# A change to a kernel

A Trainium2 kernel in Tile for eight cores. Each change is traced through the code before it is run; then its result is given, and at the end why.

## The inputs

From the reference program:

~~~python
D_MODEL = 1024
BATCH = 1
SEQ = 512
DEPTH = 1
DEC_BATCH = 1
DEC_SEQ = 256
PAST_LEN = 128
DA_HEADS = 4
DA_HEAD_DIM = 64
DA_V_DIM = 2 * DA_HEAD_DIM
DA_WIDTH = DA_HEADS * DA_V_DIM
Q_BLOCK = 128
T5_BUCKETS = 32
T5_MAX_DIST = 128
GRID_W = 64
NA_HEADS = 8
NA_HEAD_DIM = 64
NA_WIDTH = NA_HEADS * NA_HEAD_DIM
NA_ROWS_MAX = 8
NA_COLS = 16
SPLIT_SIZES = (
    DA_HEADS * 2 * DA_HEAD_DIM,
    DA_HEADS * 2 * DA_HEAD_DIM,
    DA_WIDTH,
    DA_WIDTH,
    NA_WIDTH,
    NA_WIDTH,
    NA_WIDTH,
    NA_WIDTH,
    2 * D_MODEL,
)
IN_WIDTH = 4 * DA_WIDTH + 4 * NA_WIDTH + 2 * D_MODEL
NORM_EPS = 1e-6
SUBLN_EPS = 1e-5
kernel_name = "gated_diffattn_natten_encoder"
_drawn_inputs = setup_float32
def setup_float32(seed: int = 0) -> dict:
    key = jax.random.key(0)
    ks = jax.random.split(key, 15)
    def nrm(k, shape, scale):
        return jax.random.normal(k, shape, jnp.float32) * scale
    return {
        "x_prompt": nrm(ks[0], (BATCH, SEQ, D_MODEL), 1.0),
        "x_sample": nrm(ks[1], (DEC_BATCH, DEC_SEQ, D_MODEL), 1.0),
        "t5_rel_bias": nrm(ks[2], (T5_BUCKETS, DA_HEADS), 0.5),
        "pre_norm_w": 1.0 + nrm(ks[3], (DEPTH, D_MODEL), 0.05),
        "post_norm_w": 1.0 + nrm(ks[4], (DEPTH, D_MODEL), 0.05),
        "w_in": nrm(ks[5], (DEPTH, D_MODEL, IN_WIDTH), D_MODEL ** -0.5),
        "lambda_q1": nrm(ks[6], (DEPTH, DA_HEAD_DIM), 0.1),
        "lambda_k1": nrm(ks[7], (DEPTH, DA_HEAD_DIM), 0.1),
        "lambda_q2": nrm(ks[8], (DEPTH, DA_HEAD_DIM), 0.1),
        "lambda_k2": nrm(ks[9], (DEPTH, DA_HEAD_DIM), 0.1),
        "subln_w": 1.0 + nrm(ks[10], (DEPTH, DA_V_DIM), 0.05),
        "na_rpb": nrm(ks[11], (DEPTH, NA_HEADS, 2 * NA_ROWS_MAX - 1, 2 * NA_COLS - 1), 0.5),
        "w_o_diff": nrm(ks[12], (DEPTH, DA_WIDTH, D_MODEL), DA_WIDTH ** -0.5),
        "w_o_na": nrm(ks[13], (DEPTH, NA_WIDTH, D_MODEL), NA_WIDTH ** -0.5),
        "w_out": nrm(ks[14], (DEPTH, D_MODEL, D_MODEL), D_MODEL ** -0.5),
    }
def setup_float32(seed=0):
    import zlib
    import numpy as np
    out = dict(_drawn_inputs(seed))
    spreads = {}
    factors = {'lambda_q1': 3.009, 'lambda_k2': 8.0}
    for name, (base, spread) in spreads.items():
        noise = np.random.default_rng([zlib.crc32(name.encode()), seed]).standard_normal(out[name].shape)
        drawn = base * np.exp(spread * noise) if base else spread * noise
        out[name] = jnp.asarray(drawn.astype(out[name].dtype))
    for name, factor in factors.items():
        out[name] = (out[name] * factor).astype(out[name].dtype)
    return out
def setup_inputs():
    return {k: jnp.asarray(v).astype(jnp.bfloat16) for k, v in setup_float32(0).items()}
~~~

## The kernel

This version passes the check below.

~~~python
import numpy as np
import ml_dtypes
import concourse.bass as bass
from concourse import mybir
from concourse.libnrt import PhysicalAddress, get_dma_mask_from_physical, logical_to_physical_core_id
F32 = mybir.dt.float32
BF16 = mybir.dt.bfloat16
ALU = mybir.AluOpType
ACTF = mybir.ActivationFunctionType
GROUPS = [list(range(8))]
NEG = -1.0e30
NORM_EPS = 1e-6
SUBLN_EPS = 1e-5
LAM_INIT = 0.2
def input_shard_spec():
    return {}
def _bucket_onehot():
    rel = np.arange(1024) - 511
    nb, max_exact = 16, 8
    ret = np.where(rel > 0, nb, 0)
    n = np.abs(rel)
    nf = np.maximum(n, 1).astype(np.float32)
    large = max_exact + (
        np.log(nf / np.float32(max_exact)) / np.float32(np.log(128 / max_exact)) * np.float32(nb - max_exact)
    ).astype(np.int32)
    large = np.minimum(large, nb - 1)
    bucket = ret + np.where(n < max_exact, n, large)
    return (bucket[None, :] == np.arange(32)[:, None]).astype(np.float32)
def _col_mask():
    cq = ((127 - np.arange(128)) % 64)[:, None]
    ck = np.arange(64)[None, :]
    start = np.clip(cq - 8, 0, 48)
    return np.where((ck >= start) & (ck < start + 16), 0.0, NEG).astype(np.float32)
def _constants():
    eye = np.eye(128, dtype=np.float32)
    onehot = _bucket_onehot().reshape(32, 4, 256).transpose(1, 0, 2).reshape(128, 256)
    blocks = np.repeat(np.eye(4, dtype=np.float32), 32, axis=0)
    return np.concatenate([eye, eye[::-1], _col_mask(), onehot, blocks], axis=1).astype(ml_dtypes.bfloat16)
def _selectors():
    rows = []
    for c in range(8):
        da = 1.0 if c < 4 else 0.0
        na = 1.0 - da
        rows.append([da, na, da / 128.0, da * SUBLN_EPS + na, 0.5 * (1.0 - LAM_INIT) * da, 0.5 * na, -LAM_INIT * da + na, 0.0])
    return np.array(rows, np.float32)
def kernel(tc, ins, outs):
    nc = tc.nc
    V, S, P, T, Y = nc.vector, nc.scalar, nc.gpsimd, nc.tensor, nc.sync
    xs = [ins["x_prompt"], ins["x_sample"]]
    w_in = ins["w_in"]
    const_d = nc.inline_tensor(_constants(), name="const_table")
    sel_d = nc.inline_tensor(_selectors(), name="core_sel")
    flat_d = nc.dram_tensor("flat_bias", [16, 1024], BF16)
    ET = mybir.EngineType
    with (
        tc.sbuf_pool(name="const", bufs=1) as cp,
        tc.sbuf_pool(name="work", bufs=3) as wp,
        tc.psum_pool(name="ps", bufs=1) as pp,
        tc.manual_schedule(engines={ET.PE, ET.SP, ET.Activation, ET.DVE, ET.Pool}),
    ):
        nbuf = {"s": 3, "p": 2, "f": 2, "m": 1}
        def psum(tag, name, shape=(128, 512), dtype=F32):
            return pp.tile(list(shape), dtype, tag=tag, name=name, bufs=nbuf[tag])
        every = cp.tile([128, 7, 1024], BF16, name="every")
        xt = [every[:, t, :] for t in range(6)]
        junkA = every[:, 6, :]
        wt = [cp.tile([128, 8, 128], BF16, name=f"wt{b}") for b in range(4)]
        wg = cp.tile([128, 8, 256], BF16, name="wg")
        def load_x(t, q):
            src = xs[0][0, t * 128:(t + 1) * 128, :] if t < 4 else xs[1][0, (t - 4) * 128:(t - 3) * 128, :]
            q.dma_start(out=xt[t], in_=src)
        def load_w(b, lo=0, hi=8):
            Y.dma_start(
                out=wt[b][:, lo:hi, :],
                in_=w_in[0, lo * 128:hi * 128, bass.ds(base + b * 512, 128)].rearrange("(k p) c -> p k c", p=128))
        ctab = cp.tile([128, 580], BF16, name="ctab")
        ident, aident, mask = ctab[:, 0:128], ctab[:, 128:256], ctab[:, 256:320]
        onehot, blocks = ctab[:, 320:576], ctab[:, 576:580]
        t5 = cp.tile([128, 4], BF16, name="t5")
        wrow = cp.tile([8, 128], BF16, name="wrow")
        srow = cp.tile([1, 128], BF16, name="srow")
        lam_in = cp.tile([128, 4, 64], BF16, name="lam_in")
        rp = cp.tile([8, 1024], BF16, name="rp")
        sel = cp.tile([128, 8], F32, name="sel")
        pid = Y.partition_id()
        base = (pid // 4) * 2048 + (pid % 4) * 128
        S.dma_start(out=ctab[:], in_=const_d[:, :])
        load_x(0, S)
        load_x(1, S)
        load_x(2, S)
        Y.dma_start(out=t5[:], in_=ins["t5_rel_bias"][:, :].unsqueeze(0).to_broadcast([4, 32, 4]))
        load_w(1, 0, 4)
        load_w(1, 4, 8)
        load_x(3, Y)
        load_w(0, 0, 4)
        warm = cp.tile([128, 512], BF16, name="warm")
        V.memset(rp[:], 0.0)
        V.memset(warm[:], 0.0)
        onecol = cp.tile([128, 1], BF16, name="onecol")
        V.memset(onecol[:], 1.0)
        vmask = cp.tile([128, 128], BF16, name="vmask")
        V.memset(vmask[:], 1.0)
        mhalf = cp.tile([128, 8], F32, name="mhalf")
        V.memset(mhalf[:], -0.5)
        P.dma_start(out=wrow[:], in_=ins["pre_norm_w"][0, :].rearrange("(k p) -> k p", p=128))
        P.dma_start(
            out=rp[:, 48:48 + 960].rearrange("h (r c) -> h r c", c=64)[:, :, 0:31],
            in_=ins["na_rpb"][0, :, :, :],
        )
        P.dma_start(out=srow[:], in_=ins["subln_w"][0:1, :])
        gpid = P.partition_id()
        P.dma_start(out=sel[:], in_=sel_d[bass.ds(gpid, 1), :].to_broadcast([128, 8]))
        for i, k in enumerate(["lambda_q1", "lambda_k1", "lambda_q2", "lambda_k2"]):
            P.dma_start(out=lam_in[:, i, :], in_=ins[k][0:1, :].to_broadcast([128, 64]))
        QT = cp.tile([128, 768], BF16, name="QT")
        wps = psum("m", "warm_ps")
        def warmup(n):
            for i in range(n):
                T.matmul(wps[:], warm[:, 0:128], warm[:], start=True, stop=True)
        warmup(6)
        identf = cp.tile([128, 128], F32, name="identf")
        V.tensor_copy(identf[:], ident)
        t5d = cp.tile([128, 32], BF16, name="t5d")
        wcolb = cp.tile([128, 8], BF16, name="wcolb")
        wcol = cp.tile([128, 8], F32, name="wcol")
        scol = cp.tile([128, 1], F32, name="scol")
        flat = cp.tile([32, 256], BF16, name="flat")
        E = [cp.tile([128, 896], BF16, name=f"E{m}") for m in range(2)]
        def make_wcol():
            wcol_ps = psum("f", "wcol_ps", (128, 1024), BF16)
            T.transpose(wcol_ps[:, 0:8], wrow[:, :], ident[0:8, 0:8])
            V.tensor_copy(wcolb[:], wcol_ps[:, 0:8])
            V.tensor_copy(wcol[:], wcol_ps[:, 0:8])
        def make_scol():
            scol_ps = psum("f", "scol_ps", (128, 1024), BF16)
            T.transpose(scol_ps[:, 0:1], srow[:, :], ident[0:1, 0:1])
            V.tensor_copy(scol[:], scol_ps[:, 0:1])
        def bias_t5():
            V.tensor_tensor(
                t5d[:].rearrange("p (j h m) -> p j h m", h=4, m=2),
                t5[:].unsqueeze(1).unsqueeze(3).to_broadcast([128, 4, 4, 2]),
                blocks.unsqueeze(2).unsqueeze(3).to_broadcast([128, 4, 4, 2]), ALU.mult)
        def bias_rows():
            fp = psum("f", "fp")
            T.matmul(fp[0:32, 0:256], t5d[:], onehot, start=True, stop=True)
            V.tensor_copy(flat[:], fp[0:32, 0:256])
            Y.dma_start(out=flat_d[0:8, :].rearrange("h (j c) -> j h c", j=4), in_=flat[:])
            Y.dma_start(out=flat_d[8:16, :], in_=rp[:])
        def rest_of_loads():
            load_w(0, 4, 8)
            load_x(4, Y)
            load_x(5, Y)
            for m in range(2):
                row = flat_d[bass.ds(pid * 2 + m, 1), :]
                Y.dma_start(out=E[m][:], in_=bass.AP(row.tensor, row.offset, [[1, 128], [1, 896]]))
            load_w(2)
            load_w(3)
            Y.dma_start(out=wg[:], in_=w_in[0, :, bass.ds(pid * 256 + 4096, 256)].rearrange("(k p) c -> p k c", p=128))
        def scale_w(eng, w, lo=0, hi=8):
            c = w.shape[2]
            eng.tensor_tensor(
                w[:, lo:hi, :], w[:, lo:hi, :], wcolb[:, lo:hi].unsqueeze(2).to_broadcast([128, hi - lo, c]), ALU.mult)
        isDA, isNA, msA, msB = sel[:, 0:1], sel[:, 1:2], sel[:, 2:3], sel[:, 3:4]
        hT = cp.tile([128, 8, 768], BF16, name="hT")
        ss = cp.tile([128, 6], F32, name="ss")
        rstd = cp.tile([128, 6], F32, name="rstd")
        junkV = cp.tile([128, 1024], BF16, name="junkV")
        Rb = cp.tile([128, 768], F32, name="Rb")
        tps = {}
        def xpose(t):
            g, i = t // 2, t % 2
            if g == 2:
                tps[t] = psum("pf"[i], "tp", (128, 8, 128), BF16)
                for kt in range(8):
                    T.transpose(tps[t][:, kt, :], xt[t][:, kt * 128:(kt + 1) * 128], ident)
                return
            if i == 0:
                tps[g] = [psum("sp"[h], "tp", (128, 4, 256), BF16) for h in range(2)]
            for kt in range(8):
                T.transpose(tps[g][kt // 4][:, kt % 4, i * 128:(i + 1) * 128], xt[t][:, kt * 128:(kt + 1) * 128], ident)
        def xevac_v(g):
            V.tensor_copy(hT[:, 0:4, g * 256:(g + 1) * 256], tps[g][0][:])
        def xevac_s(g):
            S.activation(hT[:, 4:8, g * 256:(g + 1) * 256], tps[g][1][:], ACTF.Copy)
        def xevac_all(t, eng):
            dst = hT[:, :, t * 128:(t + 1) * 128]
            if eng is S:
                S.activation(dst, tps[t][:], ACTF.Copy)
            else:
                V.tensor_copy(dst, tps[t][:])
        def xevac_tile(t, h, eng):
            src = tps[t // 2][h][:, :, (t % 2) * 128:(t % 2 + 1) * 128]
            dst = hT[:, 4 * h:4 * h + 4, t * 128:(t + 1) * 128]
            if eng is S:
                S.activation(dst, src, ACTF.Copy)
            else:
                V.tensor_copy(dst, src)
        def stat_s(t):
            S.activation(junkA, xt[t], ACTF.Square, accum_out=ss[:, t:t + 1])
        def stat_v(t):
            V.tensor_tensor_reduce(junkV[:], xt[t], xt[t], 1.0, 1024 * NORM_EPS, ALU.mult, ALU.add, ss[:, t:t + 1])
        def add_eps(lo, hi):
            P.tensor_scalar(ss[:, lo:hi], ss[:, lo:hi], 1024 * NORM_EPS, None, ALU.add)
        def rpow(g):
            sl = slice(2 * g, 2 * g + 2)
            P.tensor_tensor(rstd[:, sl], ss[:, sl], mhalf[:, 0:2], ALU.pow)
        rbs = {}
        def rb_mm(g):
            rbs[g] = psum("m", "rb", (128, 256))
            for i in range(2):
                T.transpose(
                    rbs[g][:, i * 128:(i + 1) * 128], rstd[:, 2 * g + i:2 * g + i + 1].to_broadcast([128, 128]), identf[:])
        def rb_cp(g):
            S.activation(Rb[:, g * 256:(g + 1) * 256], rbs[g][:], ACTF.Copy, scale=32.0)
        def bcast_rstd(g):
            rb_mm(g)
            rb_cp(g)
        def bcast_prompt():
            rb = psum("m", "rb")
            for t in range(4):
                T.transpose(rb[:, t * 128:(t + 1) * 128], rstd[:, t:t + 1].to_broadcast([128, 128]), identf[:])
            S.activation(Rb[:, 0:512], rb[:], ACTF.Copy, scale=32.0)
        KT = cp.tile([128, 768], BF16, name="KT")
        Vm = [[cp.tile([128, 2, 128], BF16, name=f"V{m}_{p}") for p in range(3)] for m in range(2)]
        zs = cp.tile([128, 768], BF16, name="zs")
        sg = [cp.tile([128, 8, 96], BF16, name=f"sg{i}") for i in range(2)]
        def proj(lhs, lo, n, mid=None, tag="f"):
            ps = psum(tag, "proj")
            for kt in range(8):
                if kt == 5 and mid:
                    mid()
                T.matmul(ps[:, 0:n], lhs(kt), hT[:, kt, lo:lo + n], start=kt == 0, stop=kt == 7)
            return ps
        def qproj(lo, n, mid=None, tag="f"):
            ps = proj(lambda kt: wt[0][:, kt, :], lo, n, mid, tag)
            def ev():
                V.scalar_tensor_tensor(
                    QT[:, lo:lo + n].rearrange("p (t q) -> p t q", q=128)[:, :, ::-1],
                    ps[:, 0:n].rearrange("p (t q) -> p t q", q=128), 0.125,
                    Rb[:, lo:lo + n].rearrange("p (t q) -> p t q", q=128), ALU.mult, ALU.mult)
            return [ev]
        def kmm(ps, lo, n, mid=None, at=5):
            for i in range(8):
                if i == at and mid:
                    mid()
                T.matmul(ps[:, lo:lo + n], wt[1][:, i, :], hT[:, i, lo:lo + n], start=i == 0, stop=i == 7)
        def kproj(lo, n, mid=None):
            ps = proj(lambda kt: wt[1][:, kt, :], lo, n, mid)
            return [lambda: V.tensor_tensor(KT[:, lo:lo + n], ps[:, 0:n], Rb[:, lo:lo + n], ALU.mult)]
        def vproj(p):
            ps = psum("f", "vps", (128, 2, 128))
            for i in range(2):
                t = 2 * p + i
                for kt in range(8):
                    T.matmul(ps[:, i, :], hT[:, kt, t * 128:(t + 1) * 128], wt[2][:, kt, :], start=kt == 0, stop=kt == 7)
            v0, v1 = Vm[0][p], Vm[1][p]
            def ev():
                V.scalar_tensor_tensor(
                    v0[:], ps[:], 32.0, rstd[:, 2 * p:2 * p + 2].unsqueeze(2).to_broadcast([128, 2, 128]), ALU.mult, ALU.mult)
                if p < 2:
                    masks()
            def masks():
                P.tensor_tensor(v1[:], v0[:], vmask[:].unsqueeze(1).to_broadcast([128, 2, 128]), ALU.mult)
                P.tensor_tensor(
                    v0[:, :, 64:128], v0[:, :, 64:128], vmask[:, 0:64].unsqueeze(1).to_broadcast([128, 2, 64]), ALU.mult)
            return [ev, masks] if p == 2 else [ev]
        def zproj(lo, n):
            ps = proj(lambda kt: wt[3][:, kt, :], lo, n)
            zf = wp.tile([128, 512], F32, name="zf", bufs=2)
            zt = wp.tile([128, 512], F32, name="zt", bufs=2)
            def ev():
                V.tensor_tensor(zf[:, 0:n], ps[:, 0:n], Rb[:, lo:lo + n], ALU.mult)
                S.activation(zt[:, 0:n], zf[:, 0:n], ACTF.Tanh, scale=0.5)
            return [ev, lambda: V.scalar_tensor_tensor(zs[:, lo:lo + n], zt[:, 0:n], 1.0, zf[:, 0:n], ALU.add, ALU.mult)]
        def gmm(ps, i, lo, n, ks):
            for kt in ks:
                T.matmul(ps[:, 0:n], wg[:, kt, i * 128:(i + 1) * 128], hT[:, kt, lo:lo + n], start=kt == 0, stop=kt == 7)
        def gev(ps, i, lo, n):
            ns = n // 64 if lo < 512 else 8
            gf = wp.tile([128, 512], F32, name="gf", bufs=3)
            gt = wp.tile([128, 512], F32, name="gt", bufs=3)
            dst = sg[i][:, lo // 64:lo // 64 + ns, 0:64] if lo < 512 else sg[i][:, :, 64:96]
            def ev():
                V.tensor_tensor(gf[:, 0:n], ps[:, 0:n], Rb[:, lo:lo + n], ALU.mult)
                S.activation(gt[:, 0:n], gf[:, 0:n], ACTF.Tanh, scale=0.5)
            def gate():
                P.tensor_scalar(dst, gt[:, 0:n].rearrange("p (s q) -> p s q", s=ns), 0.5, 0.5, ALU.mult, ALU.add)
            return [ev, gate]
        def gproj(i, lo, n):
            ps = psum("f", "proj")
            gmm(ps, i, lo, n, range(8))
            return gev(ps, i, lo, n)
        def now(stages):
            for f in stages:
                f()
        ozT = cp.tile([128, 8, 96], BF16, name="ozT")
        units = [(t, m) for t in range(6) for m in range(2)]
        state = {}
        PTs = {}
        def pe_s(u):
            t, m = units[u]
            k0, nk = (0, 512) if t < 4 else (512, 256)
            sp = psum("s", "sp")
            r = slice(64 * m, 64 * m + 64)
            T.matmul(sp[:, 0:nk], QT[r, t * 128:(t + 1) * 128], KT[r, k0:k0 + nk], start=True, stop=True)
            state[u] = sp
        def dve_max(u):
            t, m = units[u]
            nk = 512 if t < 4 else 256
            e0 = 384 - 128 * (t if t < 4 else t - 4)
            sp = state[u]
            nm = wp.tile([128, 1], F32, name="nm", bufs=5)
            V.tensor_tensor_reduce(sp[:, 0:nk], sp[:, 0:nk], E[m][:, e0:e0 + nk], -1.0, 3.0e38, ALU.add, ALU.min, nm[:])
            state[u] = (sp, nm)
        def act_exp(u):
            t, m = units[u]
            nk = 512 if t < 4 else 256
            sp, nm = state[u]
            pr = wp.tile([128, 512], BF16, name="pr", bufs=5)
            sm = wp.tile([128, 1], F32, name="sm", bufs=5)
            S.activation(pr[:, 0:nk], sp[:, 0:nk], ACTF.Exp, bias=nm[:], scale=-1.0, accum_out=sm[:])
            state[u] = (pr, sm)
        def dve_recip(u):
            pr, sm = state[u]
            rc = wp.tile([128, 1], F32, name="rc", bufs=5)
            V.reciprocal(rc[:], sm[:])
            state[u] = (pr, rc)
        def dve_diag(u):
            t, m = units[u]
            pr, rc = state[u]
            dg = wp.tile([128, 128], BF16, name="dg", bufs=5)
            P.tensor_tensor(dg[:], aid[m], rc[:].to_broadcast([128, 128]), ALU.mult)
            state[u] = (pr, dg)
        def pe_t(u):
            t, m = units[u]
            g, i = t // 2, t % 2
            pr, dg = state[u]
            if g not in PTs:
                PTs[g] = wp.tile([128, 2, 4, 256], BF16, name="PT", bufs=2)
            nkt = 4 if t < 4 else 2
            pt = psum("p", "pt", (128, 4, 128))
            for kt in range(nkt):
                T.matmul(pt[:, kt, :], pr[:, kt * 128:(kt + 1) * 128], dg[:], start=True, stop=True)
            state[u] = (pt, nkt, PTs[g][:, m, 0:nkt, i * 128:(i + 1) * 128])
        def ev_pt(u, eng):
            pt, nkt, dst = state.pop(u)
            if eng is S:
                S.activation(dst, pt[:, 0:nkt, :], ACTF.Copy)
            else:
                V.tensor_copy(dst, pt[:, 0:nkt, :])
        gstate = {}
        def pv(g):
            PT = PTs[g]
            nkt = 4 if g < 2 else 2
            kb = 0 if g < 2 else 4
            mt = psum("m" if g < 1 else "s", "op")
            op = mt[:, 0:256]
            for m in range(2):
                for kt in range(nkt):
                    T.matmul(op, Vm[m][(kb + kt) // 2][:, (kb + kt) % 2, :], PT[:, m, kt, :], start=m == 0 and kt == 0, stop=m == 1 and kt == nkt - 1)
            sq = wp.tile([128, 256], BF16, name="sq", bufs=2)
            S.activation(sq[:], op, ACTF.Square)
            gstate[g] = (mt, sq)
        def post1(g):
            post1_mm(g)
            post1_ev(g)
        def post1_mm(g):
            mt, sq = gstate[g]
            for i in range(2):
                T.matmul(mt[:, 256 + i:257 + i], sq[:, i * 128:(i + 1) * 128], onecol[:], start=True, stop=True)
        def post1_ev(g):
            mt, sq = gstate[g]
            ms = wp.tile([128, 2], F32, name="ms", bufs=2)
            V.tensor_scalar(ms[:], mt[:, 256:258], msA, msB, ALU.mult, ALU.add)
            u = wp.tile([128, 256], F32, name="u", bufs=2)
            V.scalar_tensor_tensor(u[:], mt[:, 0:256], wh[:], zs[:, g * 256:(g + 1) * 256], ALU.mult, ALU.mult)
            rs = wp.tile([128, 2], F32, name="rs", bufs=2)
            P.tensor_tensor(rs[:], ms[:], mhalf[:, 0:2], ALU.pow)
            gstate[g] = (mt, rs, u)
        def post2(g):
            mt, rs, u = gstate.pop(g)
            for i in range(2):
                T.transpose(mt[:, 256 + i * 128:384 + i * 128], rs[:, i:i + 1].to_broadcast([128, 128]), identf[:])
            if g < 2:
                dst, n = ozT[:, 4 * g:4 * g + 4, 0:64], 4
            else:
                dst, n = ozT[:, :, 64:96], 8
            V.tensor_tensor(dst, u[:].rearrange("p (s q) -> p s q", s=n), mt[:, 256:512].rearrange("p (s q) -> p s q", s=n), ALU.mult)
        bias_t5()
        xpose(0)
        bias_rows()
        rest_of_loads()
        make_wcol()
        xpose(1)
        stat_s(0)
        stat_s(1)
        xevac_v(0)
        xevac_s(0)
        scale_w(V, wt[1], 0, 4)
        scale_w(P, wt[1], 4, 8)
        add_eps(0, 2)
        rpow(0)
        xpose(2)
        xevac_tile(2, 0, V)
        xevac_tile(2, 1, S)
        stat_v(2)
        make_scol()
        kps = psum("f", "proj")
        kmm(kps, 0, 256, mid=lambda: xpose(3))
        stat_s(3)
        xevac_tile(3, 0, V)
        xevac_tile(3, 1, S)
        scale_w(V, wt[0], 0, 4)
        add_eps(3, 4)
        rpow(1)
        scale_w(P, wt[0], 4, 8)
        lsum = cp.tile([128, 2], F32, name="lsum")
        ljunk = cp.tile([128, 64], F32, name="ljunk")
        lexp = cp.tile([128, 2], F32, name="lexp")
        nl = cp.tile([128, 1], F32, name="nl")
        s1 = cp.tile([128, 1], F32, name="s1")
        wh = cp.tile([128, 1], F32, name="wh")
        maskI = cp.tile([128, 64], BF16, name="maskI")
        V.tensor_scalar(maskI[:], mask, isNA, None, ALU.mult)
        V.tensor_scalar(vmask[:, 0:64], vmask[:, 0:64], isDA, None, ALU.mult)
        def lambda_sums():
            for i in range(2):
                V.tensor_tensor_reduce(
                    ljunk[:], lam_in[:, 2 * i, :], lam_in[:, 2 * i + 1, :], 1.0, 0.0, ALU.mult, ALU.add, lsum[:, i:i + 1])
            S.activation(lexp[:], lsum[:], ACTF.Exp)
            V.tensor_scalar(wh[:], scol[:], sel[:, 4:5], sel[:, 5:6], ALU.mult, ALU.add)
        def lambda_scale():
            V.tensor_tensor(nl[:], lexp[:, 1:2], lexp[:, 0:1], ALU.subtract)
            V.tensor_scalar(s1[:], nl[:], isDA, sel[:, 6:7], ALU.mult, ALU.add)
        def lambda_aid():
            P.tensor_tensor(aids[:], aident, s1[:].to_broadcast([128, 128]), ALU.mult)
        aids = cp.tile([128, 128], F32, name="aids")
        aid = [aident, aids[:]]
        def add_mask(m, eng, lo, hi):
            Ev = E[m][:].rearrange("p (j c) -> p j c", c=64)[:, lo:hi, :]
            eng.tensor_tensor(Ev, Ev, maskI[:].unsqueeze(1).to_broadcast([128, hi - lo, 64]), ALU.add)
        lambda_sums()
        kmm(kps, 256, 256, mid=bcast_prompt, at=6)
        lambda_scale()
        lambda_aid()
        V.tensor_tensor(KT[:, 0:512], kps[:], Rb[:, 0:512], ALU.mult)
        q0 = qproj(0, 256, tag="p")
        now(q0)
        xpose(4)
        stat_s(4)
        xevac_all(4, S)
        add_mask(0, P, 0, 6)
        add_mask(1, P, 0, 6)
        pe_s(0)
        pe_s(1)
        add_mask(0, V, 6, 14)
        dve_max(0)
        xpose(5)
        q1 = qproj(256, 256)
        act_exp(0)
        xevac_all(5, V)
        add_mask(1, V, 6, 14)
        dve_max(1)
        stat_s(5)
        act_exp(1)
        scale_w(P, wt[2], 0, 4)
        dve_recip(0)
        dve_diag(0)
        add_eps(4, 6)
        rpow(2)
        now(q1)
        k2 = kproj(512, 256, mid=lambda: (pe_s(2), pe_s(3)))
        dve_max(2)
        dve_recip(1)
        dve_diag(1)
        act_exp(2)
        scale_w(P, wt[2], 4, 8)
        fill = {
            0: lambda: qproj(512, 256, mid=lambda: rb_mm(2)),
            1: lambda: vproj(0),
            2: lambda: vproj(1),
            3: lambda: zproj(0, 256),
            4: lambda: zproj(256, 256),
            5: lambda: zproj(512, 256),
            6: lambda: vproj(2),
            7: lambda: gproj(0, 512, 256),
            9: lambda: gproj(1, 512, 256),
        }
        pending = []
        for u in range(12):
            ready, pending = pending, []
            pe_t(u)
            if u + 3 < 12:
                dve_max(u + 3)
            if u + 2 < 12:
                dve_recip(u + 2)
                dve_diag(u + 2)
            if u >= 8:
                ev_pt(u, V if u == 11 else S)
            if u == 8:
                act_exp(11)
                pv(1)
            for st in ready:
                st[0]()
                if len(st) > 1:
                    pending.append(st[1:])
            if u < 8:
                ev_pt(u, S)
            if u == 0:
                pending.append(fill[0]())
                rb_cp(2)
                now(k2)
            if u + 3 < 11:
                act_exp(u + 3)
            if u < 2:
                scale_w(P, wt[3], 4 * u, 4 * u + 4)
            for kt in (2 * u - 6, 2 * u - 5) if 3 <= u < 7 else ():
                V.tensor_scalar(wg[:, kt, :], wg[:, kt, :], wcol[:, kt:kt + 1], None, ALU.mult)
            if u == 5:
                pv(0)
            if u and u in fill:
                pending.append(fill[u]())
            if u in (0, 2, 4, 6):
                pe_s(u + 4)
                pe_s(u + 5)
            if u == 6:
                post1(0)
            if u == 8:
                post2(0)
            if u == 9:
                post1(1)
            if u == 10:
                ps0 = psum("f", "proj")
                gmm(ps0, 0, 0, 256, range(0, 4))
            if u == 11:
                gmm(ps0, 0, 0, 256, range(4, 8))
                pending.append(gev(ps0, 0, 0, 256))
        ozr = cp.tile([128, 8, 96], BF16, name="ozr")
        sgr = cp.tile([128, 2, 8, 96], BF16, name="sgr")
        coll = tc.collective(replica_groups=GROUPS, shared_outs=[ozr[:], sgr[:]], sems=3)
        cc = coll.__enter__()
        pv(2)
        for st in pending:
            now(st)
        post2(1)
        ps = psum("f", "proj")
        gmm(ps, 0, 256, 256, range(0, 3))
        post1_mm(2)
        post1_ev(2)
        gmm(ps, 0, 256, 256, range(3, 8))
        now(gev(ps, 0, 256, 256))
        ps = psum("f", "proj")
        gmm(ps, 1, 0, 256, range(0, 5))
        post2(2)
        inc2 = cc.remote_dma_broadcast_einops(ozr[:], ozT[:], remote_sem=cc.sems[0], rearrange="R p S f -> S p R f")
        incs = [cc.remote_dma_broadcast_einops(sgr[:, 0], sg[0][:], remote_sem=cc.sems[1], rearrange="R p S f -> S p R f")]
        gmm(ps, 1, 0, 256, range(5, 8))
        gb = gev(ps, 1, 0, 256)
        gc = gproj(1, 256, 256)
        now(gb)
        now(gc)
        incs.append(cc.remote_dma_broadcast_einops(sgr[:, 1], sg[1][:], remote_sem=cc.sems[2], rearrange="R p S f -> S p R f"))
        cc.wait_inc(cc.sems[0], inc2, acquire=[ozr[:]])
        for i in range(2):
            cc.wait_inc(cc.sems[1 + i], incs[i], acquire=[sgr[:, i]])
        coll.__exit__(None, None, None)
        fin = tc.collective(replica_groups=GROUPS, shared_outs=[every[0:96, :, :]], sems=7)
        fc = fin.__enter__()
        wo = [cp.tile([128, 4, 1024], BF16, name=f"wo{i}") for i in range(2)]
        Y.dma_start(out=wo[0][:], in_=ins["w_o_diff"][0].rearrange("(k p) c -> p k c", p=128))
        Y.dma_start(out=wo[1][:], in_=ins["w_o_na"][0].rearrange("(k p) c -> p k c", p=128))
        wout = [cp.tile([128, 4, 1024], BF16, name=f"wout{i}") for i in range(2)]
        Y.dma_start(out=wout[0][:], in_=ins["w_out"][0, 0:512, :].rearrange("(k p) c -> p k c", p=128))
        Y.dma_start(out=wout[1][:], in_=ins["w_out"][0, 512:1024, :].rearrange("(k p) c -> p k c", p=128))
        postw = cp.tile([96, 1024], BF16, name="postw")
        Y.dma_start(out=postw[:], in_=ins["post_norm_w"][0:1, :].to_broadcast([96, 1024]))
        xo = cp.tile([96, 1024], BF16, name="xo")
        Y.dma_start(out=xo[0:64, :], in_=xs[0][0, bass.ds(pid * 64, 64), :])
        Y.dma_start(out=xo[64:96, :], in_=xs[1][0, bass.ds(pid * 32, 32), :])
        mT = [cp.tile([128, 4, 96], BF16, name=f"mT{i}") for i in range(2)]
        ysb = [[cp.tile([128, 4, 96], BF16, name=f"y{jb}_{b}") for b in range(2)] for jb in range(2)]
        for i in range(2):
            for b in range(2):
                yp = psum("pf"[b], "yp", (128, 4, 96))
                for r in range(4):
                    j = 2 * r + i
                    for kt in range(4):
                        T.matmul(yp[:, r, :], wo[b][:, kt, j * 128:(j + 1) * 128], ozr[:, b * 4 + kt, :], start=kt == 0, stop=kt == 3)
                if b == 0:
                    S.activation(ysb[i][b][:], yp[:], ACTF.Copy)
                    V.tensor_tensor(ysb[i][b][:], ysb[i][b][:], sgr[:, i, 4 * b:4 * b + 4, :], ALU.mult)
                else:
                    V.tensor_tensor(ysb[i][b][:], yp[:], sgr[:, i, 4 * b:4 * b + 4, :], ALU.mult)
            V.tensor_tensor(mT[i][:], ysb[i][0][:], ysb[i][1][:], ALU.add)
        os_ = [psum("m" if c == 3 else "s", "ot") for c in range(4)]
        ssq = cp.tile([96, 4], F32, name="ssq")
        ojunk = cp.tile([96, 1024], BF16, name="ojunk")
        otw = cp.tile([96, 1024], F32, name="otw")
        sse = [cp.tile([96, 1], F32, name=f"sse{i}") for i in range(2)]
        ro = cp.tile([96, 1], F32, name="ro")
        rms = cp.tile([96, 1], F32, name="rms")
        y = cp.tile([96, 1024], BF16, name="y")
        yn = cp.tile([96, 512], BF16, name="yn")
        parts = [slice(0, 256), slice(256, 1024)]
        quarter = [slice(256 * c, 256 * c + 256) for c in range(4)]
        S.activation(rms[:], mhalf[0:96, 0:1], ACTF.Sqrt, scale=-1.0)
        def outmm(n, c):
            kt = 2 * (n % 4) + n // 4
            T.matmul(os_[c][0:96, 0:256], mT[n // 4][:, n % 4, :], wout[kt // 4][:, kt % 4, quarter[c]], start=n == 0, stop=n == 7)
        for c in range(4):
            for n in range(4):
                outmm(n, c)
        for c in range(4):
            for n in range(4, 8):
                outmm(n, c)
            S.activation(ojunk[:, quarter[c]], os_[c][0:96, 0:256], ACTF.Square, scale=1.0 / 32.0, accum_out=ssq[:, c:c + 1])
            V.tensor_tensor(otw[:, quarter[c]], os_[c][0:96, 0:256], postw[:, quarter[c]], ALU.mult)
            if c == 1:
                V.tensor_scalar(sse[0][:], ssq[:, 0:1], ssq[:, 1:2], NORM_EPS, ALU.add, ALU.add)
            if c == 2:
                V.tensor_tensor(sse[1][:], sse[0][:], ssq[:, 2:3], ALU.add)
        S.activation(rms[:], ssq[:, 3:4], ACTF.Sqrt, bias=sse[1][:])
        V.reciprocal(ro[:], rms[:])
        for c in range(2):
            q = quarter[c]
            V.scalar_tensor_tensor(y[:, q], otw[:, q], ro[:], xo[:, q], ALU.mult, ALU.add)
        for c in (2, 3):
            q = quarter[c - 2]
            S.activation(yn[:, q], otw[:, quarter[c]], ACTF.Copy, scale=ro[:])
            V.tensor_tensor(y[:, quarter[c]], yn[:, q], xo[:, quarter[c]], ALU.add)
        for arm in tc.SwitchCoreId([ET.Pool], n=128):
            rank = arm.logical % 8
            if rank:
                peer = PhysicalAddress.from_phys(
                    logical_to_physical_core_id(arm.logical - rank, arm.node_id_4), node_id=arm.node_id_4)
                mask = get_dma_mask_from_physical(arm.pa.phys, peer.phys)
                for h in range(2):
                    fc.remote_dma(
                        every[0:96, rank - 1, parts[h]], y[:, parts[h]], remote_sem=fc.sems[rank - 1],
                        pid=peer.pnc, routing_id=peer.rid, dma_engine_mask=mask)
            else:
                n = []
                for r in range(1, 8):
                    src = logical_to_physical_core_id(arm.logical + r, arm.node_id_4)
                    n.append(bin(get_dma_mask_from_physical(src, arm.pa.phys)).count("1"))
                fc.wait_entry_barrier(synchronizes=[every[0:96, :, :]])
                for r in range(7):
                    fc.wait_inc(fc.sems[r], 2 * n[r], acquire=[every[0:96, r, :]])
        fin.__exit__(None, None, None)
        Y.dma_start(out=outs[0][0, 0:64, :], in_=y[0:64, :])
        S.dma_start(out=outs[1][0, 0:32, :], in_=y[64:96, :])
        def store(q, which, a, b):
            n = (64, 32)[which]
            rows = slice(64 * which, 64 * which + n)
            q.dma_start(
                out=outs[which][0, a * n:b * n, :].rearrange("(c p) f -> p c f", p=n), in_=every[rows, a - 1:b - 1, :])
        store(Y, 0, 1, 2)
        store(S, 0, 4, 5)
        store(Y, 0, 2, 3)
        store(S, 0, 5, 6)
        store(P, 1, 1, 2)
        store(P, 1, 2, 4)
        store(Y, 0, 3, 4)
        store(S, 0, 6, 7)
        store(P, 1, 4, 8)
        store(S, 0, 7, 8)
~~~

## The check

Each version is built for the chip and then run in the instruction-level simulator with its race detector on. The run must end, and the outputs must be finite and agree with the reference within bounds. A version can fail by a data race, a semaphore race, a deadlock, NaN or inf, wrong values, a read of memory that it has not written, or a refusal by the build. The simulator fills memory that was never written with NaN and refuses most reads of bytes that still belong to an earlier tile. Tile gives a tile its slot at its first write; tiles of one tag take their slots in the order in which the code first writes them, while other ready work may be reordered; a deadlock over slots is found when the kernel is built.

## Change 1, to the kernel above

~~~diff
--- before.py
+++ after.py
@@ -198,12 +198,10 @@
         def stat_s(t):
             S.activation(junkA, xt[t], ACTF.Square, accum_out=ss[:, t:t + 1])
         def stat_v(t):
-            V.tensor_tensor_reduce(junkV[:], xt[t], xt[t], 1.0, 1024 * NORM_EPS, ALU.mult, ALU.add, ss[:, t:t + 1])
-        def add_eps(lo, hi):
-            P.tensor_scalar(ss[:, lo:hi], ss[:, lo:hi], 1024 * NORM_EPS, None, ALU.add)
+            V.tensor_tensor_reduce(junkV[:], xt[t], xt[t], 1.0, 0.0, ALU.mult, ALU.add, ss[:, t:t + 1])
         def rpow(g):
             sl = slice(2 * g, 2 * g + 2)
-            P.tensor_tensor(rstd[:, sl], ss[:, sl], mhalf[:, 0:2], ALU.pow)
+            P.tensor_scalar(rstd[:, sl], ss[:, sl], 1024 * NORM_EPS, -0.5, ALU.add, ALU.pow)
         rbs = {}
         def rb_mm(g):
             rbs[g] = psum("m", "rb", (128, 256))
@@ -396,22 +394,21 @@
         stat_s(1)
         xevac_v(0)
         xevac_s(0)
-        scale_w(V, wt[1], 0, 4)
+        scale_w(V, wt[1], 0, 2)
+        scale_w(V, wt[1], 2, 4)
         scale_w(P, wt[1], 4, 8)
-        add_eps(0, 2)
         rpow(0)
         xpose(2)
         xevac_tile(2, 0, V)
         xevac_tile(2, 1, S)
         stat_v(2)
-        make_scol()
         kps = psum("f", "proj")
-        kmm(kps, 0, 256, mid=lambda: xpose(3))
+        kmm(kps, 0, 256, mid=lambda: xpose(3), at=4)
         stat_s(3)
         xevac_tile(3, 0, V)
         xevac_tile(3, 1, S)
+        make_scol()
         scale_w(V, wt[0], 0, 4)
-        add_eps(3, 4)
         rpow(1)
         scale_w(P, wt[0], 4, 8)
         lsum = cp.tile([128, 2], F32, name="lsum")
@@ -466,7 +463,6 @@
         scale_w(P, wt[2], 0, 4)
         dve_recip(0)
         dve_diag(0)
-        add_eps(4, 6)
         rpow(2)
         now(q1)
         k2 = kproj(512, 256, mid=lambda: (pe_s(2), pe_s(3)))
~~~

### Trace

**Step 1. The hunks in order.**
- `stat_v`: the seed of the reduce goes from `1024 * NORM_EPS` to `0.0`. It touches `ss[:, 2:3]` and `junkV`.
- `add_eps` is removed from the definitions.
- `rpow`: the Pool `tensor_tensor` with `mhalf` becomes `tensor_scalar(rstd, ss, 1024 * NORM_EPS, -0.5, ALU.add, ALU.pow)`. It touches `ss` and `rstd`, two F32 columns per group.
- `scale_w(V, wt[1], 0, 4)` is split into `0, 2` and `2, 4`.
- The calls `add_eps(0, 2)`, `add_eps(3, 4)` and `add_eps(4, 6)` are removed.
- `make_scol()` moves from before `kps` to after `xevac_tile(3, 1, S)`. This changes the order of tag "f" (two slots) and the PE and V queues.
- The first `kmm` gets `at=4`, so `xpose(3)` is issued after four matmuls, not five.

**Step 2. Is epsilon added exactly once per column?** In the old code columns 0, 1, 3, 4, 5 got it from `add_eps`, and column 2 got it through the seed of `stat_v(2)`, the only call of `stat_v`. In the new code all six columns hold plain sums of squares. `rpow(0)`, `rpow(1)` and `rpow(2)` cover 0:2, 2:4 and 4:6, and each adds 0.001024 before the power. Column 2 would have received it twice had the seed stayed, but the seed is now 0.0. The result is (sum + 1024 eps)^-0.5, later multiplied by 32 as before: `scale=32.0` in `rb_cp` and `bcast_prompt`, and 32.0 in `vproj`. No name `add_eps` is left at any call. Values agree.

**Step 3. Is each `ss` column written before its `rpow`?** Group 0: `stat_s(0)` and `stat_s(1)` stand before `rpow(0)`. Group 1: `stat_v(2)` and `stat_s(3)` stand before `rpow(1)`. Group 2: `stat_s(4)` and `stat_s(5)` stand before `rpow(2)`. The writers are on ScalarE and VectorE and the reader is on Pool, so these are tracked tile accesses for which Tile emits the waits. The removed `add_eps` calls carried no explicit wait; their Pool-to-Pool dependency on `ss` goes with them, and the new instruction depends directly on the accumulator outputs.

**Step 4. Is the new Pool instruction legal?** Both operands are SBUF F32 `[128, 2]`, so the PSUM ban on GpSimd is not touched. The argument order (out, in, scalar1, scalar2, op0, op1) matches `P.tensor_scalar(dst, ..., 0.5, 0.5, ALU.mult, ALU.add)` in `gate`, which is a two-op immediate form on the same engine. `ALU.pow` on Pool is in `P.tensor_tensor(rs[:], ms[:], mhalf[:, 0:2], ALU.pow)`. The pair add then pow in one Pool `tensor_scalar` has no printed precedent, and the Trainium skill does not say whether it is refused. Each ingredient is exercised, the base is positive so no NaN arises, and nothing printed forbids the combination. A small doubt remains here.

**Step 5. Does the split of `scale_w` cover the weights once?** The ranges 0:2 and 2:4 are disjoint and together give 0:4; Pool takes 4:8. The first call has shape `[128, 2, 128]`, with `wcolb[:, 0:2]` unsqueezed and broadcast to the same shape. `wcolb` is written in `make_wcol`, earlier on V. Matmuls `i` = 0 to 3 of `kmm` read the scaled slices after V, by tracked dependency. No column is scaled twice.

**Step 6. Does `at=4` disturb the accumulation?** For i = 0..3 the matmuls write `kps[:, 0:256]` with `start` at i = 0. Then `xpose(3)` makes eight transposes into `tps[1][0]` (tag "s") and `tps[1][1]` (tag "p"), at columns 128:256. Each tile is 4 x 256 x 2 = 2048 bytes, one full bank. A transpose clears the written bits of its own bank, and those banks are not that of `kps`. Matmuls 4..7 then continue the sum. The second `kmm`, on columns 256:512, clears bits of the whole `kps` bank at its start, but the first group has then ended with `stop` at i = 7, and no later matmul adds to columns 0:256. The sum holds.

**Step 7. Can `xpose(3)` collide with `xevac_tile(2, ...)`?** Those evacuations on V and S read columns 0:128 of the same banks and precede `xpose(3)` in the code. Tile's bank tracking makes PE wait for them. Moving the transposes one matmul earlier moves the wait, not its existence.

**Step 8. Tag "f" by hand.** First writes are now in the order `fp`, `wcol_ps`, `kps`, `scol_ps`, `tp` of t = 5, then `q1`'s `proj`.
- `kps` needs the slot of `fp`, released after `V.tensor_copy(flat[:], ...)`.
- `scol_ps` needs the slot of `wcol_ps`, released after the two V copies in `make_wcol`.
- `tp` for t = 5 and `q1` need the slots of `scol_ps` and `kps`. The `scol` copy and the V line writing `KT[:, 0:512]` both come before `xpose(5)`.

At most two "f" tiles are live at any point, so `kps` stays resident while `scol_ps` uses the other bank, and the transpose of `srow` clears no bits of `kps`.

**Step 9. Is there a cycle through the moved block?** On PE the `scol` transpose sits behind `kmm` matmuls 4..7, which need `hT` from S and `wt[1][:, 4:8]` from Pool. Pool reaches that scaling before `rpow(0)`. On V the `scol` copy sits after `xevac_tile(3, 0, V)`, which needs only `xpose(3)`, issued before matmul 4. V's next item, scaling `wt[0]`, waits for the copy, and nothing on PE ahead of the `scol` transpose needs `wt[0]`. Every wait points backwards in the code.

**Step 10. Is `scol` ready for its reader?** `wh` is computed in `lambda_sums()`, called after the new place of `make_scol()`. The readers of `wh` are in `post1_ev`, much later. `srow` is loaded by a Pool DMA at the beginning. The single-column bf16 transpose may zero the neighbouring half-word in `scol_ps`, which nobody reads.

**Step 11. Weighing.** Epsilon accounting, slot order, accumulation and queue order all close. The riskiest new access is `scol_ps` beside the live `kps` in tag "f"; it is closed by the copies in `make_wcol` that free the other slot. The remaining doubt is a build refusal of the fused add and pow on Pool, judged unlikely. The forecast is a pass.

Verdict before the run: it passes the check (chance of passing: 89 in 100).

### Result

The version was refused by the build.

~~~text
AssertionError: tensor_scalar on nc.gpsimd: op0=add and op1=pow must each be one of bypass, add, subtract, mult, max, min, is_equal, is_gt, is_ge, is_le, is_lt, the Pool engine's TENSOR_SCALAR op set (neuron-cc: NCC_IXCG966 "Instruction engine check failed (Pool)"; a bit-vector op pair is a Vector-engine-only form there, NCC_IBIR766). not_equal and the bit-vector ops run on nc.vector.tensor_scalar; divide, pow, mod and abs_max on neither engine's tensor_scalar
~~~

## Trying a fix

The message refuses a `tensor_scalar` on nc.gpsimd with op0=add and op1=pow. The changed line in `rpow` is the only such pair: `P.tensor_scalar(rstd[:, sl], ss[:, sl], 1024 * NORM_EPS, -0.5, ALU.add, ALU.pow)`. Step 4 raised this doubt but let the line pass. Add is in the listed Pool set; pow is in neither engine's, so moving the line to V would not help. The printed precedent for pow is a Pool `tensor_tensor`, in `post1_ev`. A repair has to add epsilon once to both columns and then take the power in an accepted form. Doing both inside `rpow` keeps the zero seed of `stat_v` and the removal of `add_eps`. The other Pool `tensor_scalar`, in `gate`, uses mult and add, which are allowed.

~~~diff
--- before.py
+++ after.py
@@ -202,5 +202,6 @@
         def rpow(g):
             sl = slice(2 * g, 2 * g + 2)
-            P.tensor_scalar(rstd[:, sl], ss[:, sl], 1024 * NORM_EPS, -0.5, ALU.add, ALU.pow)
+            P.tensor_scalar(ss[:, sl], ss[:, sl], 1024 * NORM_EPS, None, ALU.add)
+            P.tensor_tensor(rstd[:, sl], ss[:, sl], mhalf[:, 0:2], ALU.pow)
         rbs = {}
         def rb_mm(g):
~~~

Both instructions have forms that the passing kernel used: an in-place add on `ss` and a power with `mhalf`. Each group is called once, after both of its sums are written, so every column gets epsilon once. Both operations work on the same partitions, with a tracked dependency between them. No tile or PSUM slot is added. The refusal could have hidden a fault in the moved `make_scol` or in `at=4`, but their slots, banks and queue order close, so a pass is likely. Chance of passing: 94 in 100.

The patched version passed the check.

The run confirms that the add and the power, issued as two Pool instructions inside `rpow`, pass the check; the patched version was not run on a chip. The patch cures the refusal. It gives up the fusion into one instruction: the Pool add that `add_eps` made is back, now inside `rpow`. It keeps the zero seed, the split `scale_w`, `at=4` and the moved `make_scol()`. Those parts passed together, and no run tested one alone.

## Why change 1 failed

The deciding rule comes from the build's own message: an engine's `tensor_scalar` has an op set of its own, and each of its two ops must be in it. Before the change the add stood alone in `add_eps` (for column 2 it was the seed of `stat_v`), and the power went through `tensor_tensor` with `mhalf`, another instruction. `rpow(0)` is the first call that issues the refused pair, so it is the likely place of the assertion.

On a chip. The build refuses this version, so no program exists and nothing reaches a chip.

The trace in hindsight. Step 4 went wrong. It met the right question, but closed it with "nothing printed forbids the combination". It assumed that two ingredients, each legal in its own place, make a legal instruction: the two immediates of `gate` and the power of `post1_ev` belong to different instructions with their own op sets.

The printed code gave a sign. Every `tensor_scalar` in the kernel before the change, on either engine, uses only mult and add, while each power on Pool goes through `tensor_tensor` with a tile filled with -0.5. Apart from one `Sqrt` activation that reads it, that constant tile would have little reason if a scalar pow were accepted.

Step 11 carried the error on: it ranked `scol_ps` beside `kps` as the riskiest access and judged a refusal by the build unlikely. Steps 2 and 8 hold: the patched version keeps their accounting of epsilon and their order of first writes in tag "f", and it passed.

To carry over. When a change brings an ALU op into a `tensor_scalar`, alone or in a pair, check it against the set that the engine has for that instruction: `pow` passing in a Pool `tensor_tensor` says nothing about `tensor_scalar`. A constant tile such as `mhalf` used in place of an immediate is a reason to suspect that the immediate form is refused.
